# A change to a kernel

A Trainium2 kernel in raw Bass. Each change is traced through the code before it is run; then its result is given, and at the end why.

## The inputs

From the reference program:

~~~python
D_MODEL = 1024
BATCH = 1
SEQ = 256
DEPTH = 1
FOX_HEADS = 8
FOX_HEAD_DIM = 64
FOX_WIDTH = FOX_HEADS * FOX_HEAD_DIM
RET_HEADS = 4
RET_HEAD_DIM = 128
RET_WIDTH = RET_HEADS * RET_HEAD_DIM
MIX_WIDTH = FOX_WIDTH + RET_WIDTH
D_FF = 4 * D_MODEL
Q_BLOCK = 128
RET_CHUNK = 128
ROPE_BASE = 10000.0
EPS = 1e-6
N_MOD = 6
IN_COLS = 4 * FOX_WIDTH + FOX_HEADS + 4 * RET_WIDTH
DEPTH_2 = 2
NSA_HEADS = 8
NSA_KV_GROUPS = 2
NSA_HPG = NSA_HEADS // NSA_KV_GROUPS
NSA_HEAD_DIM = 64
NSA_WIDTH = NSA_HEADS * NSA_HEAD_DIM
NSA_KV_WIDTH = NSA_KV_GROUPS * NSA_HEAD_DIM
NSA_N_KV = 6
CMP_BLOCK = 32
CMP_STRIDE = 16
SEL_BLOCK = 64
SEL_TOP_N = 16
WINDOW = 512
NSA_QBLOCK = 64
POOL_WINDOWS = (2, 4, 8, 16)
POOL_GROUPS = len(POOL_WINDOWS)
POOL_WIDTH = D_MODEL - NSA_WIDTH
POOL_GROUP_DIM = POOL_WIDTH // POOL_GROUPS
A_IN = NSA_WIDTH + NSA_N_KV * NSA_KV_WIDTH + 3 * NSA_HEADS + POOL_WIDTH
GLA_HEADS = 4
GLA_KEY_WIDTH = D_MODEL // 2
GLA_VAL_WIDTH = D_MODEL
GLA_GATE_RANK = 16
def setup_inputs(seed=0):
    out = dict(first_inputs(seed))
    for name, value in second_inputs(seed + 1).items():
        if name != "x":
            out[name + "_2"] = value
    return out
def setup_inputs(seed=0):
    import zlib
    import numpy as np
    out = dict(_drawn_inputs(seed))
    spreads = {}
    factors = {'q_norm_gain': 8.0,
     'k_norm_gain': 8.0,
     'fox_out_gain': 8.0,
     'ret_out_gain': 7.239,
     'a_cmp_pos_2': 7.672,
     'a_cmp_b1_2': 54.69,
     'c_gate_b_2': 5.543}
    for name, (base, spread) in spreads.items():
        noise = np.random.default_rng([zlib.crc32(name.encode()), seed]).standard_normal(out[name].shape)
        drawn = base * np.exp(spread * noise) if base else spread * noise
        out[name] = __import__('jax').numpy.asarray(drawn.astype(out[name].dtype))
    for name, factor in factors.items():
        out[name] = (out[name] * factor).astype(out[name].dtype)
    return out
~~~

## The kernel

This version passes the check below. Parts that the changes do not touch are left out, as marked.

~~~python
from contextlib import ExitStack
import concourse.bass as bass
from concourse import mybir
F32 = mybir.dt.float32
F32R = mybir.dt.float32r
BF16 = mybir.dt.bfloat16
ACT = mybir.ActivationFunctionType
ALU = mybir.AluOpType
AX = mybir.AxisListType.X
P = 128
D = 1024
S = 256
NT = S // P
KC = D // P
# ... lines 15 to 19 left out
TW = 1024
RAW = 6
SPL = 6
LEAD = 3
BLK = 4
KPT = 2
# ... lines 26 to 31 stand in the diff
FF_COL = 2048
A_IN = [(512, 512), (0, 512), (1024, 280), (1304, 512)]
C_IN = [0, 512, 1024, 1536, 2048, 2560]
A16_COL = 3072
T_IN = 0
T_OUT = T_IN + BLK * len(W_IN)
T_MLP0 = T_OUT + 2 * BLK
T_AIN = T_MLP0 + MLP_TILES
T_AOUT = T_AIN + BLK * len(A_IN)
T_MLP1 = T_AOUT + 2 * BLK
T_CIN = T_MLP1 + MLP_TILES
T_COUT = T_CIN + BLK * len(C_IN)
T_MLP2 = T_COUT + 2 * BLK
T_END = T_MLP2 + MLP_TILES
# ... lines 46 to 65 left out
W_AT = [r for r, (kind, n) in enumerate(RAW_SEQ) if kind == "w"]
ADA_AT = [r for r, (kind, n) in enumerate(RAW_SEQ) if kind == "ada"]
def raw_full_at(r):
    return 16 * sum(2 if RAW_SEQ[a][0] == "ada" and RAW_SEQ[a][1] < ADA_FIRST else 1 for a in range(r % RAW, r + 1, RAW))
def raw_of(s):
    return W_AT[s]
# ... lines 72 to 85 left out
def constants():
# ... lines 87 to 117 left out
    for g, w in enumerate((2, 4, 8, 16)):
# ... lines 119 to 128 left out
def block_program(nc, dram, out):
    with ExitStack() as ctx:
# ... lines 131 to 135 left out
        whi = sb("whi", [P, SPL, TW], F32R)
        wlo = sb("wlo", [P, SPL, TW], F32R)
        x = sb("x", [P, NT, D])
        hT_hi = sb("hT_hi", [P, KC, S], F32R)
        hT_lo = sb("hT_lo", [P, KC, S], F32R)
# ... lines 141 to 145 left out
        uhi = sb("uhi", [P, 2, 512], F32R)
        ulo = sb("ulo", [P, 2, 512], F32R)
        sc = sb("sc", [P, 2, 512])
        pr = sb("pr", [P, 2, 512])
# ... lines 150 to 155 stand in the diff
        wsm2 = sb("wsm2", [P, KC, 32], F32R)
        lfT = sb("lfT", [16, S])
        cvec = sb("cvec", [P, 4, KC])
        pscale = sb("pscale", [P, 4])
# ... lines 160 to 183 left out
        raw_done = sem("raw_done")
        w_used = sem("w_used")
        half_done = sem("half_done")
        prod_done = sem("prod_done")
# ... lines 188 to 214 left out
        relu_done, uhi_done, ulo_done, usq, up_mm, up_tr = [sem(n) for n in (
            "relu_done", "uhi_done", "ulo_done", "usq", "up_mm", "up_tr")]
# ... lines 217 to 220 left out
        ct_tr, ct_done, cv_mm, pm_mm, pm_done, py_mm, pl_hi, pl_lo, at_w, on_hi, on_lo = [sem(n) for n in (
# ... lines 222 to 229 left out
        def bank(pb, t):
            if pb == 2:
                return AT[:, 2 + t, :]
            return PJ[:, 2 * (1 - pb if pb < 2 else pb % 2) + t, :]
        B_IN, B_OUT = 0, 8
        B_MLP0, B_AIN = 10, 12
        B_AOUT, B_MLP1, B_CIN = 16, 18, 20
# ... lines 237 to 261 left out
        def split_dst(n, j):
            if n in (1, 7) and j == 0:
                return u4(uhi), u4(ulo)
            return hT_hi[:, 4 * j:4 * j + 4, :], hT_lo[:, 4 * j:4 * j + 4, :]
# ... lines 266 to 268 left out
        GLA_E = [(sc[:, 0, :], sc[:, 1, :], pr[:, 0, :]), (prT[:, 0, :], prT[:, 1, :], pr[:, 1, :])]
# ... lines 270 to 272 left out
        def _(sp):
            def slot_wait(r):
                if r >= RAW:
                    sp.wait_ge(raw_done, r - RAW + 1)
# ... lines 277 to 280 left out
            def fetch_w(s, src, view=None):
                fetch(raw_of(s), src, view)
                r = raw_of(s) + 1
# ... lines 284 to 286 left out
            def fetch_ada(r):
# ... lines 288 to 296 left out
                else:
                    rows = slice(n % KC * P, (n % KC + 1) * P)
# ... lines 299 to 314 left out
            def fetch_mlp(w1, w2, s0):
                at = lambda v, n: bass.ds(v, n) if not isinstance(v, int) else slice(v, v + n)
                def up(j, half):
                    src = w1[half * 512:(half + 1) * 512, at(j * FFB, FFB)]
                    return src.rearrange("(k p) n -> p k n", p=P), w1_view
                def down(j, f):
                    return w2[at(j * FFB + f * P, P), :], None
                def steps(m):
                    return [down(m + 1, 0), down(m + 1, 1), up(m + 3, 0), up(m + 3, 1)]
                for k, f in enumerate([up(0, 0), up(0, 1), up(1, 0), up(1, 1), down(0, 0), down(0, 1), up(2, 0), up(2, 1)]):
                    fetch_w(s0 + k, *f)
                with sp.Fori(0, TURNS) as i:
                    for q in range(TURN):
                        for k, (src, view) in enumerate(steps(i * TURN + q)):
                            r = raw_of(s0 + 8 + 4 * q + k)
# ... lines 330 to 337 stand in the diff
            for r in range(4):
                fetch_ada(r)
            for q, (b, i) in enumerate(FIRST):
                fetch_w(T_IN + q, *proj_tile(dram["w_in"][0], i * KPT * P, W_IN[b]))
            for b, col in list(enumerate(W_IN))[FIRST_BLOCKS:]:
# ... lines 343 to 345 left out
            for b, (col, n) in enumerate(A_IN):
                fetch_block(dram["a_w_in_2"][0], T_AIN + BLK * b, col, n)
            fetch_out(dram["a_w_out_2"][0], T_AOUT, 512)
            fetch_mlp(dram["mlp_w1_2"][0], dram["mlp_w2_2"][0], T_MLP1)
            for b, col in enumerate(C_IN):
                fetch_block(dram["c_w_in_2"][0], T_CIN + BLK * b, col)
# ... lines 352 to 360 left out
        def _(pool):
# ... lines 362 to 421 left out
            pool.wait_ge(pl_lo, 4)
# ... lines 423 to 447 left out
        def _(act):
# ... lines 449 to 454 left out
            def hi_to(s1):
                while nxt[0] <= s1:
                    s = nxt[0]
                    r = raw_of(s)
                    act.wait_ge(raw_full[r % RAW], raw_full_at(r))
                    if s >= SPL:
                        act.wait_ge(w_used, s - SPL + 1)
                    nc.scalar.activation(whi[:, s % SPL, :], raw_slot(r), ACT.Copy).then_inc(hi_done, 1)
                    nxt[0] += 1
            def tiles(s0, s1, after, first=()):
                for s in range(s0, s1):
                    if s - s0 not in first:
                        hi_to(s + LEAD)
                    for step in after.get(s - s0, ()):
                        step()
                    hi_to(s + LEAD)
            def quarter_hi(n, q):
                t, j = QUARTERS[n][q]
                act.wait_ge(tr_done, units(n) + q + 1)
                if n in T_LAST and in_hT(n, j):
                    act.wait_ge(w_used, T_LAST[n])
# ... lines 476 to 498 left out
            def mlp(m, s0):
                j0 = m * MLP_STEPS
                def hi(k, i):
                    s, r = s0 + k, raw_of(s0 + k)
                    act.wait_ge(raw_full[r % RAW], i * (4 * TURN // RAW * 16) + raw_full_at(r))
                    act.wait_ge(w_used, i * (4 * TURN) + (s - SPL + 1))
                    nc.scalar.activation(whi[:, s % SPL, :], raw_slot(r), ACT.Copy).then_inc(hi_done, 1)
# ... lines 506 to 519 stand in the diff
                        act.wait_ge(up_mm, m + 1)
                        if m:
                            act.wait_ge(usq, j0)
                    else:
                        act.wait_ge(w_used, s0 + 2)
                    ins = nc.scalar.activation(pr[:, 0, t * FFB:(t + 1) * FFB], AT[:, 2 * t, 0:FFB], ACT.Relu)
                ins.then_inc(relu_done, 1)
                act.wait_ge(up_tr, m + 1)
                nc.scalar.activation(uhi[:, 0, :], AT[:, 3, :], ACT.Copy).then_inc(uhi_done, 1)
                hi_to(s0 + 7)
                relu(1)
                with act.Fori(0, TURNS) as i:
                    for q in range(TURN):
                        for k in range(4):
                            hi(8 + 4 * q + k, i)
                        relu(2 + q, i)
# ... lines 536 to 543 stand in the diff
            act.wait_ge(acc_zero, 2)
            for w in range(2):
                act.dma_start(acc[0:1, 0:2 * D].rearrange("a (g w c) -> a g w c", g=BLK, w=2)[:, :, w, :],
                              dram["b_ada"][:, w * D:(w + 1) * D].rearrange("a (g c) -> a g c", g=BLK)).then_inc(ld_bada, 16)
            act.wait_ge(ld_c, 16)
            nc.scalar.activation(cvec[:, 1, :], cvec[:, 0, :], ACT.Exp, scale=-1.0).then_inc(exp_c, 1)
            for t in range(NT):
                act.wait_ge(ld_x[t], 16)
                nc.scalar.activation(kT[:, t * D:(t + 1) * D], x[:, t, :], ACT.Square,
# ... lines 553 to 562 left out
            def h_quarter(g):
# ... lines 564 to 569 left out
                for k in (2 * g, 2 * g + 1):
                    c = 2 * g + k
                    how = dict(scale=modc[:, c + 2:c + 3], bias=modc[:, c:c + 1])
                    nc.scalar.activation(hT_hi[:, k, :], xT[:, k, :], ACT.Identity, **how).then_inc(h0_hi, 1)
                    if k >= 4:
                        act.wait_ge(h0_lo, k - 3)
                    nc.scalar.activation(pr[:, g % 2, S * (k % 2):S * (k % 2 + 1)], xT[:, k, :], ACT.Identity,
                                         **how).then_inc(h0_32, 1)
            hi_to(0)
            h_quarter(0)
            hi_to(2)
# ... lines 581 to 589 left out
            for g in range(1, BLK):
                hi_to(FIRST_BLOCKS * g + 1)
                h_quarter(g)
                hi_to(FIRST_BLOCKS * g + 2)
# ... lines 594 to 603 left out
            def head_squares(b):
                act.wait_ge(w_used, T_IN + 10 + b)
                for t in range(NT):
                    if b > 0:
                        act.wait_ge(sc_free, 2 * (b - 1) + t + 1)
                    nc.scalar.activation(sc[:, t, :], bank(b, t), ACT.Square).then_inc(sq_done, 1)
# ... lines 610 to 631 left out
            def block_out(pb, s_end, col, n=512, scale=1.0):
                act.wait_ge(w_used, s_end)
# ... lines 634 to 647 left out
            def fox_squares(t):
                act.wait_ge(at_out, t + 1)
                act.wait_ge(sc_free, 4 + t)
                nc.scalar.activation(sc[:, 0, :], proj[:, t, FQ:FQ + 512], ACT.Square).then_inc(sq_done, 1)
# ... lines 652 to 667 left out
            def gates_ln(b, col):
                act.wait_ge(w_used, T_IN + BLK * (b + 1))
# ... lines 670 to 718 left out
            def keys_out():
                act.wait_ge(w_used, T_AIN + 4)
                for t in range(NT):
# ... lines 722 to 725 left out
                    nc.scalar.activation(proj[:, t, 768:1024], bank(B_AIN, t)[:, 256:512], ACT.Copy)\
# ... lines 727 to 755 left out
            def u_out():
                act.wait_ge(w_used, T_AIN + 16)
                for t in range(NT):
                    nc.scalar.activation(proj[:, t, N_U:N_U + 512], bank(B_AIN + 3, t), ACT.Copy).then_inc(bank_free[1], 1)
# ... lines 760 to 764 left out
            def pooled_hi():
                for g in range(4):
                    act.wait_ge(py_mm, g // 2 + 1)
                    nc.scalar.activation(u4(uhi)[:, g, :], PJ[:, 2 + g // 2, (g % 2) * S:(g % 2 + 1) * S], ACT.Copy,
                                         scale=pscale[:, g:g + 1]).then_inc(pl_hi, 1)
            def nsa_hi(t):
                act.wait_ge(at_pv, PV_DONE[1][t])
                act.wait_ge(cv_mm, 1)
                act.wait_ge(w_used, T_AOUT)
                nc.scalar.activation(hT_hi[:, 0:4, rows_of(t)], AT[:, NSA_O[t], :].rearrange("p (c s) -> p c s", c=4),
                                     ACT.Copy).then_inc(on_hi, 1)
            tiles(T_AIN, T_AOUT, {
# ... lines 777 to 779 left out
                7: [lambda: block_out(B_AIN + 1, T_AIN + 8, 0, scale=0.125), hidden_bias],
# ... lines 781 to 783 left out
                11: [lambda: block_out(B_AIN + 2, T_AIN + 12, 1024, 280), branch_gates, lambda: exps(7), cmp_exp],
                12: [lambda: exps(8)],
                13: [lambda: nt_out(7, kT[0:64, 1536:2048]), cmp_out, lambda: exps(9)],
                14: [lambda: exps(10)],
                15: [u_out, lambda: exps(11), means_out, lambda: exps(12), pooled_hi, lambda: exps(13)],
            }, range(12, 15))
            tiles(T_AOUT, T_AOUT + 4, {
# ... lines 791 to 798 stand in the diff
            mlp(1, T_MLP1)
            act.wait_ge(ld_gla, 96)
            act.wait_ge(ffT_mm, 1)
            nc.scalar.activation(wsm2[:, :, 0:16], wsm[:, :, :], ACT.Copy).then_inc(wsm_hi_done, 1)
            hi_to(T_CIN + 1)
            for q in range(4):
                hi_to(T_CIN + 1 + q) if q in (1, 2) else None
# ... lines 806 to 809 left out
            def gla_ln():
                for t in range(NT):
                    act.wait_ge(z_abs, t + 1)
                    ins = nc.scalar.activation(pr[:, t, :], prT[:, t, :], ACT.Exp, scale=-1.0)
                link(ins)
                for t in range(NT):
                    nc.scalar.activation(prT[:, t, :], pr[:, t, :], ACT.Ln, bias=1.0).then_inc(z_ln, 1)
# ... lines 817 to 831 left out
            def gla_squares(t):
                act.wait_ge(go_mm, t + 1)
                for h in range(4):
                    c = slice(256 * (h % 2), 256 * (h % 2 + 1))
                    ins = nc.scalar.activation((sc, pr)[t][:, h // 2, c], AT[:, 2 * t + h // 2, c], ACT.Square,
# ... lines 837 to 839 left out
            def r_ln(j):
                act.wait_ge(w_used, T_CIN + 20 + 4 * j)
                gate_ln([bank(B_CIN + 4 + j, t) for t in range(NT)], [r_at(j, t) for t in range(NT)])
# ... lines 843 to 845 left out
            tiles(T_CIN, T_COUT, {
                3: [lambda: block_out(B_CIN, T_CIN + 4, 0, scale=P ** -0.5)], 4: [rank_out],
                5: [gla_ln], 7: [lambda: block_out(B_CIN + 1, T_CIN + 8, 512)],
                8: [lambda: gla_exps(0), lambda: gla_exps(1)], 9: [decays],
                11: [lambda: block_out(B_CIN + 2, T_CIN + 12, 1024)] + [lambda f=f: g_out(f) for f in range(3)],
                12: [lambda: g_out(3)], 15: [lambda: block_out(B_CIN + 3, T_CIN + 16, 1536)],
# ... lines 852 to 854 left out
                23: [lambda: hi_to(T_CIN + 27), lambda: r_ln(1), lambda: r_sig(1)],
            })
            tiles(T_COUT, T_COUT + 4, {
                2: [lambda: quarter_hi(7, 2), lambda: quarter_hi(7, 3)],
            })
            hi_to(T_MLP2 + 1)
# ... lines 861 to 865 left out
        def _(dve):
# ... lines 867 to 875 left out
            def lo_to(s1):
                raw_to(W_AT[s1 + 1] if s1 + 1 < T_END else len(RAW_SEQ))
            def raw_to(end):
                while nxt[0] < end:
                    r = nxt[0]
                    kind, n = RAW_SEQ[r]
                    if kind == "w":
                        dve.wait_ge(hi_done, n + 1)
                        tt(wlo[:, n % SPL, :], raw_slot(r), whi[:, n % SPL, :].bitcast(F32),
                           ALU.subtract).then_inc(raw_done, 1)
                    else:
                        dve.wait_ge(raw_full[r % RAW], raw_full_at(r))
                        before, last_ada[0] = last_ada[0], r
                        if n < ADA_FIRST:
# ... lines 890 to 896 left out
                            if q == 0:
                                if g >= 2:
                                    dve.wait_ge(mod_mm, g - 1)
                                ts(odd, raw_slot(r)[:, 512:], c, None, ALU.mult).then_inc(raw_done, 1)
                            else:
                                dve.wait_ge(raw_done, before + 1)
                                stt(odd, raw_slot(r)[:, 512:], c, odd, ALU.mult, ALU.add).then_inc(raw_done, 1)
                        else:
                            dve.wait_ge(raw_done, before + 1)
                            sums = acc[:, ADA_ORDER[n // KC] * D:(ADA_ORDER[n // KC] + 1) * D]
                            stt(sums, raw_slot(r), cvec[:, 3, n % KC:n % KC + 1], sums, ALU.mult, ALU.add)\
                                .then_inc(raw_done, 1)
                    nxt[0] += 1
            def tiles(s0, s1, after, first=()):
                for s in range(s0, s1):
                    if s - s0 not in first:
                        raw_to(raw_of(s + LEAD) + 1)
                    for step in after.get(s - s0, ()):
                        step()
                    lo_to(s + LEAD)
            def quarter_lo(n, q):
                t, j = QUARTERS[n][q]
                dve.wait_ge(hThi_done, units(n) + q + 1)
                hi, lo = split_dst(n, j)
                tt(lo[:, :, rows_of(t)], tr_bank(n, t, j).rearrange("p (c s) -> p c s", c=4),
                   hi[:, :, rows_of(t)].bitcast(F32), ALU.subtract).then_inc(hTlo_done, 1)
# ... lines 923 to 928 left out
            MLP_BANKS = (B_MLP0, B_MLP1, B_MLP2)
            mod = lambda i: acc[:, i * D:(i + 1) * D]
            half = lambda j: slice(512 * j, 512 * (j + 1))
            def product_wait(pb, t, h, s_end):
                if t == 0:
                    dve.wait_ge(prod_done, 2 * PROD[pb] + h + 1)
                elif pb in MLP_BANKS and h == 0:
                    dve.wait_ge(half_done, MLP_BANKS.index(pb) + 1)
                else:
                    dve.wait_ge(w_used, s_end[h])
            def add_gated(pb, t, h, s_end, gate):
                product_wait(pb, t, h, s_end)
                tmp = sc[:, h, :]
                xs = x[:, t, half(h)]
                ins = tt(tmp, bank(pb + h, t), gate[:, half(h)], ALU.mult)
# ... lines 944 to 946 left out
            def ln_half(n, pb, t, h, s_end):
                product_wait(pb, t, h, s_end)
                xs = x[:, t, half(h)]
                stt(xs, xs, ALPHA, bank(pb + h, t), ALU.mult, ALU.add).then_inc(bank_free[(pb + h) % 2], 1)
                dve.wait_ge(bank_free[(pb + h) % 2], 2 * ((pb + h) // 2) + t + 1)
                link(nc.vector.bn_stats(bn[:, t, 6 * h:6 * h + 6], xs))
            def ln_end(n, t, between=None):
                c = S_LN + 2 * n + t
                link(nc.vector.bn_aggr(bn[:, t, 12:14], bn[:, t, 0:12].rearrange("p (a b) -> p a b", a=2)))
                ts(stat[:, c:c + 1], bn[:, t, 13:14], LN_EPS, None, ALU.add).then_inc(var_ready, 1)
                dve.wait_ge(ld_row, 32 * (n + 1))
                for j in range(2):
                    xs = x[:, t, half(j)]
                    link(stt(xs, xs, bn[:, t, 12:13], rows[:, 0, half(j)], ALU.subtract, ALU.mult))
                    rstd_wait() if j == 0 else None
                    stt(xs, xs, rstd[:, c:c + 1], rows[:, 1, half(j)], ALU.mult, ALU.add).then_inc(src_ready, 1)
                    between() if j == 0 and between else None
# ... lines 964 to 970 stand in the diff
                ln_half(n, pb, 1, 0, s_end)
                quarter_lo(stage, 0)
                ln_half(n, pb, 1, 1, s_end)
                ln_end(n, 1, lambda: quarter_lo(stage, 1))
                quarter_lo(stage, 2)
                quarter_lo(stage, 3)
            def gate_min(k, z, e):
                dve.wait_ge(gt_ln, k + 1)
                return stt(e, z, 0.0, e, ALU.min, ALU.subtract).then_inc(gt_min, 1)
            def mlp(m, s0):
                j0 = m * MLP_STEPS
                def lo(k, i):
                    s, r = s0 + k, raw_of(s0 + k)
                    dve.wait_ge(hi_done, i * (4 * TURN) + (s + 1))
                    tt(wlo[:, s % SPL, :], raw_slot(r), whi[:, s % SPL, :].bitcast(F32), ALU.subtract)\
                        .then_inc(raw_done, 1)
                def square(j, i=None):
                    n = j0 + j
                    at = lambda v: v if i is None else i * TURN + v
                    dve.wait_ge(relu_done, at(n + 1))
                    if n >= 1:
                        dve.wait_ge(ulo_done, at(n))
# ... lines 993 to 999 stand in the diff
                lo_to(s0 + 3)
                dve.wait_ge(uhi_done, j0 + 1)
                tt(ulo[:, 0, :], AT[:, 3, :], uhi[:, 0, :].bitcast(F32), ALU.subtract).then_inc(ulo_done, 1)
                lo_to(s0 + 7)
                square(1)
                with dve.Fori(0, TURNS) as i:
                    for q in range(TURN):
                        for k in range(4):
                            lo(8 + 4 * q + k, i)
                        square(2 + q, i)
# ... lines 1010 to 1017 stand in the diff
            link(tt(cvec[:, 3, :], cvec[:, 2, :], cvec[:, 0, :], ALU.mult))
            for t in range(NT):
                dve.wait_ge(sq_done, t + 1)
                variance(S_N1 + t, 1, D)
            def h_low(g):
                for k in (2 * g, 2 * g + 1):
                    dve.wait_ge(h0_hi, k + 1)
                    dve.wait_ge(h0_32, k + 1)
                    tt(hT_lo[:, k, :], pr[:, g % 2, S * (k % 2):S * (k % 2 + 1)], hT_hi[:, k, :].bitcast(F32),
                       ALU.subtract).then_inc(h0_lo, 1)
# ... lines 1028 to 1034 left out
            tt(wsm2[:, :, 8:16], wsm[:, :, 0:8], wsm2[:, :, 0:8].bitcast(F32), ALU.subtract).then_inc(wsm_done, 1)
# ... lines 1036 to 1041 left out
            def ff_end():
                dve.wait_ge(ff_ln, 1)
                stt(lf[:, 4, :], lf[:, 0, :], 0.0, lf[:, 3, :], ALU.min, ALU.subtract).then_inc(ff_done, 1)
            def head_norm(b, col, sq0, between=None):
# ... lines 1046 to 1053 left out
                for t in range(NT):
                    c = col + 8 * t
                    rstd_wait()
                    tt(heads8(proj[:, t, FQ + 512 * b:FQ + 512 * (b + 1)]), heads8(bank(b, t)),
# ... lines 1058 to 1101 left out
            def rotate(b, dst, k):
                dve.wait_ge(w_used, T_IN + BLK * (b + 1))
# ... lines 1104 to 1134 left out
            def ret_gates():
                for t in range(NT):
                    o = proj[:, t, FK:FK + 512]
                    gate_min(2 + t, bank(7, t), proj[:, t, RG:RG + 512])
                    tt(o, o, bank(7, t), ALU.mult).then_inc(bank_free[1], 1)
# ... lines 1140 to 1145 left out
            tiles(T_IN, T_OUT, {
# ... lines 1147 to 1153 left out
                27: [lambda: decayed(0), lambda: decayed(1), lambda: quarter_lo(1, 0), lambda: quarter_lo(1, 1)],
# ... lines 1155 to 1157 left out
            tiles(T_OUT, T_OUT + 4, {
                1: [lambda: quarter_lo(1, 2), lambda: quarter_lo(1, 3)],
            })
            s_end = (T_OUT + 6, T_OUT + 8)
            def norm2_half(t, h, between=None):
                add_gated(B_OUT, t, h, s_end, mod(2)).then_inc(x_upd, 1)
# ... lines 1164 to 1179 left out
            lo_to(T_MLP0 - 1)
            norm2_half(0, 0)
            lo_to(T_MLP0)
            norm2_half(0, 1)
            norm2_end(0, lambda: lo_to(T_MLP0 + 1))
            norm2_half(1, 0, lambda: quarter_lo(2, 0))
            norm2_half(1, 1)
            norm2_end(1, lambda: quarter_lo(2, 1))
# ... lines 1188 to 1198 stand in the diff
            def block_keys():
                dve.wait_ge(ld_nsa, 48)
                dve.wait_ge(ld_nsm, 48)
                for i in range(2):
                    dve.wait_ge(nt_done, i + 1)
                    for a in range(2):
                        own = slice(64 * a, 64 * a + 64)
# ... lines 1206 to 1242 left out
            def cmp_max():
# ... lines 1244 to 1247 left out
                tt(csr, csr, wide(cred[:, 0, :], NCMP), ALU.subtract).then_inc(cs_sub, 1)
# ... lines 1249 to 1257 left out
            def weigh(n):
                br, t, heads = GROUPS[n]
                dve.wait_ge(at_exp, n + 1)
                h = slice(8 * br + heads[0], 8 * br + heads[-1] + 1)
# ... lines 1262 to 1265 left out
                p_ = pr[:, n % 2, :].rearrange("p (u k) -> p u k", u=len(heads))
                tt(p_, p_, wide(v, 512 // len(heads)), ALU.mult).then_inc(at_w, 1)
            def nsa_lo(t):
                dve.wait_ge(on_hi, t + 1)
                tt(hT_lo[:, 0:4, rows_of(t)], AT[:, NSA_O[t], :].rearrange("p (c s) -> p c s", c=4),
                   hT_hi[:, 0:4, rows_of(t)].bitcast(F32), ALU.subtract).then_inc(on_lo, 1)
            def pooled_lo():
                for g in range(4):
                    dve.wait_ge(pl_hi, 2 * (g // 2) + 2)
                    stt(u4(ulo)[:, g, :], PJ[:, 2 + g // 2, (g % 2) * S:(g % 2 + 1) * S], pscale[:, g:g + 1],
                        u4(uhi)[:, g, :].bitcast(F32), ALU.mult, ALU.subtract).then_inc(pl_lo, 1)
            tiles(T_AIN, T_AOUT, {
# ... lines 1278 to 1286 left out
            tiles(T_AOUT, T_AOUT + 4, {
                0: [lambda: maxima(14), lambda: probs_out(12), lambda: weigh(13)],
                1: [lambda: maxima(15), lambda: probs_out(13), lambda: weigh(14)],
                2: [lambda: maxima(16), lambda: probs_out(14), lambda: weigh(15)],
                3: [lambda: nsa_lo(0), lambda: maxima(17), lambda: probs_out(15), lambda: weigh(16)],
            }, range(4))
# ... lines 1293 to 1315 stand in the diff
                    dve.wait_ge(z_mm, t + 1)
                    link(tt(la(t), AT[:, 2 + t, :], acc[:, GB:GB + 512], ALU.add))
                    stt(prT[:, t, :], la(t), -1.0, la(t), ALU.mult, ALU.max).then_inc(z_abs, 1)
            def gla_log():
                for t in range(NT):
                    dve.wait_ge(z_ln, t + 1)
                    stt(la(t), la(t), 0.0, prT[:, t, :], ALU.min, ALU.subtract).then_inc(loga_done, 1)
# ... lines 1323 to 1353 left out
            logit = lambda j, t: bank(B_CIN + 4 + j, t)
# ... lines 1355 to 1368 left out
            def gla_norm(j, t):
                rstd_wait() if j == 0 else None
                for h in (2 * j, 2 * j + 1):
                    c = slice(256 * (h % 2), 256 * (h % 2 + 1))
# ... lines 1373 to 1387 left out
            tiles(T_CIN, T_COUT, {
# ... lines 1389 to 1391 left out
                22: [lambda: quarter_lo(7, 0), lambda: quarter_lo(7, 1)],
                23: [lambda: r_gain(1), norm_second, lambda: r_min(1), lambda: gated(1, 0), lambda: gated(1, 1)],
            })
            tiles(T_COUT, T_COUT + 4, {
                1: [lambda: quarter_lo(7, 2), lambda: quarter_lo(7, 3)],
# ... lines 1397 to 1399 left out
            for t in range(NT):
                for h in range(2):
                    ln_half(3, B_MLP2, t, h, (T_END, T_END))
                ln_end(3, t)
        @block.tensor
        def _(pe):
# ... lines 1406 to 1417 left out
            def three(o, a, b, hi, lo, start, stop):
                mm(o, a, hi, start=start, stop=False)
                mm(o, a, lo, start=False, stop=False)
                return mm(o, b, hi, start=False, stop=stop)
            def tile_part(o, s, t, hi, lo, k0, n=512, start=False, stop=False):
                for kk in range(KPT):
                    w = slice(512 * kk, 512 * kk + n)
                    ins = three(o[:, 0:n], hi[:, k0 + kk, rows_of(t)], lo[:, k0 + kk, rows_of(t)], whi[:, s % SPL, w],
                                wlo[:, s % SPL, w], start and kk == 0, stop and kk == KPT - 1)
# ... lines 1427 to 1430 left out
            def tile_of(pb, s0, i, n=512):
                s = s0 + i
                pe.wait_ge(raw_done, raw_of(s) + 1)
                for t in range(NT):
                    if i == 0:
                        bank_wait(pb, t)
                    ins = tile_part(bank(pb, t), s, t, hT_hi, hT_lo, KPT * i, n, i == 0, i == BLK - 1)
                ins.then_inc(w_used, 1)
            def first_block(pb, s0, stage, turn1):
                for t in range(NT):
# ... lines 1441 to 1443 left out
                    for i in range(BLK):
                        if i % 2 == 0:
                            pe.wait_ge(hTlo_done, units(stage) + 2 * t + i // 2 + 1)
                        if t == 0:
                            pe.wait_ge(raw_done, raw_of(s0 + i) + 1)
# ... lines 1449 to 1462 stand in the diff
                if t == 0:
                    pe.wait_ge(raw_done, raw_of(s) + 1)
                ins = tile_part(bank(pb + h, t), s, t, hT_hi, hT_lo, k0 + KPT * i, stop=i == 1)
                if t == NT - 1:
                    ins.then_inc(w_used, 1)
                elif i == 1:
                    ins.then_inc(prod_done, 1)
            def out_second(pb, s0, k0, done, ready, early, t0=0):
                for t in range(t0, NT):
                    pe.wait_ge(done, ready + t + 1)
                    for q in range(4):
                        if t == NT - 1 and q == 3:
                            early()
                        out_tile(pb, s0, k0, t, q)
            def small(n, done):
                for k in range(KC):
                    mm(AT[0:2 * n, 0, 0:S], wsm2[:, k, 0:2 * n], hT_hi[:, k, :], start=k == 0, stop=False,
                       skip_group_check=True)
                    ins = mm(AT[0:n, 0, 0:S], wsm2[:, k, 0:n], hT_lo[:, k, :], start=False, stop=k == KC - 1,
                             skip_group_check=True)
                ins.then_inc(done, 1)
            def mod_bcast(n, bank0):
                pe.wait_ge(raw_done, ADA_AT[KC * n + KC - 1] + 1)
# ... lines 1486 to 1490 left out
            def mlp(m, s0, pb, stage, src, early=None, spare=None):
                j0 = m * MLP_STEPS
                def up_first(t, half):
                    pe.wait_ge(hTlo_done, units(stage) + 2 * t + half + 1)
                    s = s0 + half
                    if t == 0:
                        pe.wait_ge(raw_done, raw_of(s) + 1)
                    for kk in range(4):
                        k = 4 * half + kk
                        w = slice(kk * FFB, (kk + 1) * FFB)
                        ins = three(AT[:, 2 * t, 0:FFB], hT_hi[:, k, rows_of(t)], hT_lo[:, k, rows_of(t)],
                                    whi[:, s % SPL, w], wlo[:, s % SPL, w], k == 0, k == KC - 1)
                    if t == NT - 1:
                        ins.then_inc(w_used, 1)
                    elif half == 1:
                        ins.then_inc(up_mm, 1)
                def turn_first():
                    pe.wait_ge(usq, j0 + 1)
                    for f in range(2):
                        for t in range(NT):
                            c = f * S + t * P
                            ins = nc.tensor.transpose(AT[:, 3, c:c + P],
                                                      pr[:, 1, t * FFB + f * P:t * FFB + (f + 1) * P], ident)
                    ins.then_inc(up_tr, 1)
                def up(j, k0, i=None, middle=None):
                    at = lambda v, d: v if i is None else i * d + v
                    if j0 + j >= 2:
                        pe.wait_ge(relu_done, at(j0 + j - 1, TURN))
                    for half in range(2):
                        s = s0 + k0 + half
                        pe.wait_ge(raw_done, at(raw_of(s) + 1, 4 * TURN))
                        if middle and half:
                            middle()
                        for kk in range(4):
                            k = 4 * half + kk
                            for f in range(2):
                                o = AT[:, j % 2, f * S:(f + 1) * S]
                                c = slice(kk * FFB + f * P, kk * FFB + (f + 1) * P)
                                first = k == 0 and f == 0
                                last = k == KC - 1
                                mm(o, whi[:, s % SPL, c], hT_hi[:, k, :], start=first, stop=False, skip_group_check=True)
                                mm(o, whi[:, s % SPL, c], hT_lo[:, k, :], start=False, stop=False, skip_group_check=True)
                                ins = mm(o, wlo[:, s % SPL, c], hT_hi[:, k, :], start=False, stop=last,
# ... lines 1534 to 1543 stand in the diff
                    for f in range(2):
                        s = s0 + k0 + f
                        pe.wait_ge(raw_done, at(raw_of(s) + 1, 4 * TURN))
                        for t in range(NT):
                            for h in range(2):
                                if first and f == 0:
                                    bank_wait(pb + h, t)
                                ins = down_part(j, s, f, t, h, first and f == 0)
                        ins.then_inc(w_used, 1)
# ... lines 1553 to 1559 left out
                up(1, 2, middle=turn_first)
                down(0, 4, first=True)
                with pe.Fori(0, TURNS) as i:
                    for q in range(TURN):
# ... lines 1564 to 1594 stand in the diff
                before = [g for g in range(0 if fox else NF, n) if S_BANK[g] == S_BANK[n]]
                if before:
                    pe.wait_ge(at_exp, before[-1] + 1)
                kw = P * (t + 1)
                for u, h in enumerate(heads):
                    rows = slice(0, 104) if fox else slice(0, 64)
# ... lines 1601 to 1606 left out
            def prob_transposes(n):
# ... lines 1608 to 1614 left out
                for c in range(4):
                    ins = nc.tensor.transpose(AT[:, 2, c * P:(c + 1) * P], pr[:, n % 2, c * P:(c + 1) * P], ident)
                ins.then_inc(at_tr, 1)
            def mixer(pb, s0, stage, turn1, cols, between):
                first_block(pb, s0, stage, turn1)
                for b, n in enumerate(cols):
# ... lines 1621 to 1631 left out
            def mod_sums(g):
                for k in range(2):
                    if k == 0:
                        pe.wait_ge(ada_even, 4 * (g + 1))
                    else:
                        pe.wait_ge(raw_done, ADA_AT[4 * g + 3] + 1)
# ... lines 1638 to 1759 left out
            for s, (b, i) in enumerate(FIRST):
                for t in range(NT):
                    if t == 0:
                        if b == 0:
                            pe.wait_ge(h0_lo, 2 * (i + 1))
                        pe.wait_ge(raw_done, raw_of(T_IN + s) + 1)
# ... lines 1766 to 1768 left out
                ins.then_inc(w_used, 1)
# ... lines 1770 to 1903 left out
                     pool_mix, lambda: V_(10), lambda: T_(11), lambda: S_(13)],
            }
            mixer(B_AIN, T_AIN, 3, quarters(3, from_x, (2, 3), [(mod_row, 8)]), [n for _, n in A_IN], between)
            between = {0: [lambda: V_(11), lambda: T_(12), lambda: S_(14)],
# ... lines 1908 to 1917 stand in the diff
            out_tile(B_AOUT, T_AOUT, 0, 0, 0)
            V_(15)
            T_(16)
            out_tile(B_AOUT, T_AOUT, 0, 0, 1)
            out_tile(B_AOUT, T_AOUT, 0, 0, 2)
            V_(16)
# ... lines 1924 to 1929 stand in the diff
                pe.wait_ge(wsm_done, 2)
                small(16, aT_mm)
            def gate_logits():
# ... lines 1933 to 1962 left out
            def gla_scores(t):
                pe.wait_ge(g_trd, 4)
                for h in range(4):
                    c = slice(h * S + t * P, h * S + (t + 1) * P)
# ... lines 1967 to 2033 left out
~~~

## The check

Each version is built for the chip and then run in the instruction-level simulator with its race detector on. The run must end, and the outputs must be finite and agree with the reference within bounds. A version can fail by a data race, a semaphore race, a deadlock, NaN or inf, wrong values, a read of memory that it has not written, or a refusal by the build. The simulator fills memory that was never written with NaN and refuses most reads of bytes that still belong to an earlier tile.

## Change 1, to the kernel above

~~~diff
--- before.py
+++ after.py
@@ -26,6 +26,7 @@
 FFB = 256
 MLP_STEPS = FF // FFB
 MLP_TILES = 4 * MLP_STEPS
+TAIL = (13, 14, 15)
 TURN = 6
 TURNS = 2
 W_IN = [0, 512, 1024, 1536, 2056, 2568, 3080, 3592]
@@ -150,6 +151,9 @@
         prT = sb("prT", [P, 2, 512])
         cst = sb("cst", [P, C_SBUF])
         tab = sb("tab", [P, 1536])
+        blocks4 = lambda a: a.rearrange("p (b s) -> p b s", b=4)
+        u_slot = lambda j: (blocks4(uhi[:, j % 2, :]), blocks4(ulo[:, j % 2, :])) if j < MLP_STEPS - 1 else \
+            (hT_hi[:, 0:4, P:], hT_lo[:, 0:4, P:])
         identb = sb("identb", [P, P], BF16)
         negb = sb("negb", [P, P], BF16)
         wsm = sb("wsm", [P, KC, 16])
@@ -330,8 +334,7 @@
                             sp.wait_ge(raw_done, i * (4 * TURN) + (r - RAW + 1))
                             dst = raw_slot(r)
                             sp.dma_start(dst if view is None else view(dst), src).then_inc(raw_full[r % RAW], 16)
-                for k, f in enumerate([down(13, 0), down(13, 1), up(15, 0), up(15, 1),
-                                       down(14, 0), down(14, 1), down(15, 0), down(15, 1)]):
+                for k, f in enumerate([up(15, 0), up(15, 1)] + [down(j, f) for j in TAIL for f in range(2)]):
                     fetch_w(s0 + MLP_TILES - 8 + k, *f)
             for t in range(NT):
                 sp.dma_start(x[:, t, :], dram["x"][0, rows_of(t), :]).then_inc(ld_x[t], 16)
@@ -506,14 +509,14 @@
                 def relu(j, i=None):
                     n = j0 + j
                     at = lambda v, d: v if i is None else i * d + v
-                    used = s0 + (2 + 2 * j if j < 2 else 4 * j)
+                    used = s0 + (2 + 2 * j if j < 2 else 4 * j if j < MLP_STEPS - 1 else MLP_TILES - 6)
                     act.wait_ge(w_used, at(used, 4 * TURN))
                     if n >= 1:
                         act.wait_ge(usq, at(n, TURN))
                         act.wait_ge(uhi_done, at(n, TURN))
                     nc.scalar.activation(pr[:, 0, :], AT[:, j % 2, :], ACT.Relu).then_inc(relu_done, 1)
                     act.wait_ge(relu_done, at(n + 1, TURN))
-                    nc.scalar.activation(uhi[:, j % 2, :], pr[:, 0, :], ACT.Square).then_inc(uhi_done, 1)
+                    nc.scalar.activation(u_slot(j)[0], blocks4(pr[:, 0, :]), ACT.Square).then_inc(uhi_done, 1)
                 hi_to(s0 + 3)
                 for t in range(NT):
                     if t == 0:
@@ -536,8 +539,9 @@
                 nxt[0] = s0 + MLP_TILES - 8
                 hi_to(s0 + MLP_TILES - 5)
                 relu(MLP_STEPS - 2)
+                hi_to(s0 + MLP_TILES - 3)
+                relu(MLP_STEPS - 1)
                 hi_to(s0 + MLP_TILES - 1)
-                relu(MLP_STEPS - 1)
             act.dma_start(cvec[:, 0, :], dram["c"].rearrange("a (k p) -> p (a k)", p=P),
                           allow_slow_non_contiguous=True).then_inc(ld_c, 16)
             act.dma_start(cst[:, 0:C_MIX], dram["const_c"][:, 0:C_MIX]).then_inc(ld_cst, 16)
@@ -791,8 +795,8 @@
                 0: [lambda: exps(14)], 1: [lambda: exps(15)], 2: [lambda: exps(16)],
                 3: [lambda: nsa_hi(0), lambda: exps(17)],
             }, range(4))
+            nsa_hi(1)
             hi_to(T_MLP1 + 1)
-            nsa_hi(1)
             for q in range(4):
                 quarter_hi(5, q)
                 hi_to(T_MLP1 + 3) if q == 1 else None
@@ -964,7 +968,7 @@
             def out_norm(n, pb, s_end, stage):
                 lo_to(s_end[1] - 1)
                 ln_half(n, pb, 0, 0, s_end)
-                lo_to(s_end[1])
+                lo_to(s_end[1]) if n else None
                 ln_half(n, pb, 0, 1, s_end)
                 lo_to(s_end[1] + 1)
                 ln_end(n, 0)
@@ -993,7 +997,8 @@
                     tt(pr[:, 1, :], pr[:, 0, :], pr[:, 0, :], ALU.mult).then_inc(usq, 1)
                     dve.wait_ge(usq, at(n + 1))
                     dve.wait_ge(uhi_done, at(n + 1))
-                    tt(ulo[:, j % 2, :], pr[:, 1, :], uhi[:, j % 2, :].bitcast(F32), ALU.subtract).then_inc(ulo_done, 1)
+                    hi, low = u_slot(j)
+                    tt(low, blocks4(pr[:, 1, :]), hi.bitcast(F32), ALU.subtract).then_inc(ulo_done, 1)
                 lo_to(s0 + 2)
                 dve.wait_ge(relu_done, j0 + 1)
                 tt(pr[:, 1, :], pr[:, 0, :], pr[:, 0, :], ALU.mult).then_inc(usq, 1)
@@ -1010,8 +1015,9 @@
                 nxt[0] = raw_of(s0 + MLP_TILES - 8)
                 lo_to(s0 + MLP_TILES - 5)
                 square(MLP_STEPS - 2)
+                lo_to(s0 + MLP_TILES - 3)
+                square(MLP_STEPS - 1)
                 lo_to(s0 + MLP_TILES - 1)
-                square(MLP_STEPS - 1)
             dve.wait_ge(exp_c, 1)
             link(ts(cvec[:, 1, :], cvec[:, 1, :], 1.0, None, ALU.add))
             link(nc.vector.reciprocal(cvec[:, 2, :], cvec[:, 1, :]))
@@ -1188,11 +1194,11 @@
             quarter_lo(2, 2)
             quarter_lo(2, 3)
             mlp(0, T_MLP0)
-            lo_to(T_AIN + 1)
             dve.wait_ge(mod_row, 8)
             for t in range(NT):
                 for h in range(2):
                     add_gated(B_MLP0, t, h, (T_AIN, T_AIN), mod(5)).then_inc(src_ready, 1)
+                lo_to(T_AIN + 1) if t == 0 else None
                 for j in range(2):
                     quarter_lo(3, 2 * t + j)
                 lo_to(T_AIN + 3)
@@ -1293,23 +1299,25 @@
             lo_to(T_AOUT + 7)
             probs_out(16)
             weigh(17)
-            lo_to(T_MLP1)
             probs_out(17)
-            lo_to(T_MLP1 + 1)
             nsa_lo(1)
             out_norm(0, B_AOUT, (T_AOUT + 6, T_AOUT + 8), 5)
             mlp(1, T_MLP1)
             dve.wait_ge(wsm_hi_done, 2)
             tt(wsm2[:, :, 16:32], wsm[:, :, :], wsm2[:, :, 0:16].bitcast(F32), ALU.subtract).then_inc(wsm_done, 1)
+            ln_half(1, B_MLP1, 0, 0, (T_CIN, T_CIN))
+            ln_half(1, B_MLP1, 0, 1, (T_CIN, T_CIN))
+            ln_end(1, 0)
+            ln_half(1, B_MLP1, 1, 0, (T_CIN, T_CIN))
+            lo_to(T_CIN)
+            quarter_lo(6, 0)
+            quarter_lo(6, 1)
             lo_to(T_CIN + 1)
-            for t in range(NT):
-                ln_half(1, B_MLP1, t, 0, (T_CIN, T_CIN))
-                ln_half(1, B_MLP1, t, 1, (T_CIN, T_CIN))
-                lo_to(T_CIN + 3) if t else None
-                ln_end(1, t)
-                quarter_lo(6, 2 * t)
-                quarter_lo(6, 2 * t + 1)
-                lo_to(T_CIN + 2)
+            ln_half(1, B_MLP1, 1, 1, (T_CIN, T_CIN))
+            lo_to(T_CIN + 2)
+            ln_end(1, 1, lambda: lo_to(T_CIN + 3))
+            quarter_lo(6, 2)
+            quarter_lo(6, 3)
             la = lambda t: acc[:, LOGA + 512 * t:LOGA + 512 * (t + 1)]
             def gla_abs():
                 for t in range(NT):
@@ -1449,14 +1457,15 @@
                         ins = tile_part(bank(pb, t), s0 + i, t, hT_hi, hT_lo, KPT * i, 512, i == 0, i == BLK - 1)
                         if t == NT - 1:
                             ins.then_inc(w_used, 1)
-            def out_first(pb, s0, q):
+            def out_first(pb, s0, q, tiles=range(NT)):
                 h, i = q // 2, q % 2
                 pe.wait_ge(raw_done, raw_of(s0 + q) + 1)
-                for t in range(NT):
+                for t in tiles:
                     if i == 0:
                         bank_wait(pb + h, t)
                     ins = tile_part(bank(pb + h, t), s0 + q, t, u4(uhi), u4(ulo), KPT * i, start=i == 0)
-                ins.then_inc(w_used, 1)
+                if t == NT - 1:
+                    ins.then_inc(w_used, 1)
             def out_tile(pb, s0, k0, t, q):
                 h, i = q // 2, q % 2
                 s = s0 + 4 + q
@@ -1534,10 +1543,10 @@
                                          skip_group_check=True)
                         ins.then_inc(w_used, 1)
                 def down_part(j, s, f, t, h, first=False, last=False):
-                    c = slice(f * S + t * P, f * S + (t + 1) * P)
+                    b = 2 * f + t
                     w = slice(512 * h, 512 * (h + 1))
-                    return three(bank(pb + h, t), uhi[:, j % 2, c], ulo[:, j % 2, c], whi[:, s % SPL, w],
-                                 wlo[:, s % SPL, w], first, last)
+                    hi, lo = u_slot(j)
+                    return three(bank(pb + h, t), hi[:, b, :], lo[:, b, :], whi[:, s % SPL, w], wlo[:, s % SPL, w], first, last)
                 def down(j, k0, i=None, first=False):
                     at = lambda v, d: v if i is None else i * d + v
                     pe.wait_ge(ulo_done, at(j0 + j + 1, TURN))
@@ -1564,31 +1573,27 @@
                         up(2 + q, 6 + 4 * q, i)
                         down(1 + q, 8 + 4 * q, i)
                 up(14, 54)
-                down(13, 56)
-                up(15, 58)
-                if spare:
-                    spare()
-                for t in range(NT):
-                    if t == 0:
-                        parts = [(j, f, h) for j in (14, 15) for h in range(2) for f in range(2)]
-                    else:
-                        parts = [(j, f, h) for h in range(2) for j in (14, 15) for f in range(2)]
-                    for j, f, h in parts:
-                        s = s0 + (60 if j == 14 else 62) + f
-                        last = j == MLP_STEPS - 1 and f == 1
-                        if t == 0 and h == 0:
-                            if f == 0:
-                                pe.wait_ge(ulo_done, j0 + j + 1)
-                            pe.wait_ge(raw_done, raw_of(s) + 1)
-                        elif t == NT - 1 and h == 1 and j == 14 and f == 1 and early:
-                            early()
-                        ins = down_part(j, s, f, t, h, last=last)
-                        if t == 0 and last:
-                            ins.then_inc(prod_done, 1)
-                        elif t == NT - 1 and h == 1:
-                            ins.then_inc(w_used, 1)
-                        elif t == NT - 1 and last:
-                            ins.then_inc(half_done, 1)
+                up(15, 56)
+                for t in range(NT):
+                    for j, h in [(13, 0), (13, 1), (14, 0), (15, 0), (14, 1), (15, 1)]:
+                        if spare and t == 0 and j == 14 and h == 0:
+                            spare()
+                        for f in range(2):
+                            s = s0 + MLP_TILES - 6 + 2 * TAIL.index(j) + f
+                            last = j == MLP_STEPS - 1 and f == 1
+                            if t == 0 and h == 0:
+                                if f == 0:
+                                    pe.wait_ge(ulo_done, j0 + j + 1)
+                                pe.wait_ge(raw_done, raw_of(s) + 1)
+                            elif t == NT - 1 and h == 1 and j == 14 and f == 1 and early:
+                                early()
+                            ins = down_part(j, s, f, t, h, last=last)
+                            if t == 0 and last:
+                                ins.then_inc(prod_done, 1)
+                            elif t == NT - 1 and h == 1:
+                                ins.then_inc(w_used, 1)
+                            elif t == NT - 1 and last:
+                                ins.then_inc(half_done, 1)
             def softmax_scores(n):
                 br, t, heads = GROUPS[n]
                 fox = n < NF
@@ -1908,10 +1913,9 @@
                        1: [lambda: V_(12), lambda: T_(13), lambda: S_(15)],
                        2: [lambda: V_(13), lambda: T_(14), lambda: S_(16)],
                        3: [lambda: V_(14), lambda: T_(15), lambda: S_(17)]}
+            pe.wait_ge(pl_lo, 4)
             for q in range(4):
-                if q == 0:
-                    pe.wait_ge(pl_lo, 4)
-                out_first(B_AOUT, T_AOUT, q)
+                out_first(B_AOUT, T_AOUT, q, range(NT) if q < 2 else (0,))
                 for step in between[q]:
                     step()
             pe.wait_ge(on_lo, 1)
@@ -1924,6 +1928,8 @@
             T_(17)
             out_tile(B_AOUT, T_AOUT, 0, 0, 3)
             V_(17)
+            for q in (2, 3):
+                out_first(B_AOUT, T_AOUT, q, (1,))
             out_second(B_AOUT, T_AOUT, 0, on_lo, 0, quarters(5, from_x, (0,), [(on_lo, 2)]), 1)
             mlp(1, T_MLP1, B_MLP1, 5, from_x, quarters(6, from_x, (0, 1)))
             def gate_inputs():
~~~

### Trace

1. Hunks in order.
- TAIL = (13, 14, 15) is added.
- `u_slot(j)` gives uhi/ulo slot j % 2 for j < 15, and `hT_hi[:, 0:4, P:]`, `hT_lo[:, 0:4, P:]` for j = 15.
- SP fetches the last eight MLP tiles as up 15, then down 13, 14, 15.
- ACT `relu`: `used` for j = 15 becomes MLP_TILES - 6, and the output goes to `u_slot`. The end order is hi 59, relu 14, hi 61, relu 15, hi 63.
- ACT before mlp(1): `nsa_hi(1)` moves ahead of `hi_to(T_MLP1 + 1)`.
- DVE `out_norm`: one `lo_to` only if n.
- DVE `square`: `ulo` through `u_slot`, with a new end order.
- DVE after mlp(0): `lo_to(T_AIN + 1)` moves after the t = 0 adds.
- DVE around A_OUT: `lo_to(T_MLP1)` and `lo_to(T_MLP1 + 1)` removed. The LN after mlp(1) is unrolled.
- PE: `out_first` takes tiles, `down_part` uses `u_slot`, the MLP tail is rewritten, and `out_first` q = 2, 3 for t = 1 is put after `V_(17)`.

2. MLP tile numbering. FF is 4096 (MLP_STEPS 16, MLP_TILES 64). The loops run up 2..13 and down 1..12 on tiles 6..53, and up(14, 54) takes 54 and 55. `up(15, 56)` takes 56 and 57, matching the fetch. The tail uses `s0 + MLP_TILES - 6 + 2 * TAIL.index(j) + f`: 58, 59 for j = 13, 60, 61 for 14, 62, 63 for 15. Fetch and use agree.

3. Does relu(15) overwrite hT while up(15) still reads it? It waits `w_used` at s0 + 58, which counts tiles 56 and 57, both incremented by up(15). DVE writes the hT_lo part after `relu_done` and `uhi_done` of j = 15, so it inherits that order. Slot 1 of uhi, holding j = 13, is no longer overwritten by j = 15. Shapes: `blocks4(pr[:, 0, :])` is [P, 4, 128], equal to hT_hi[:, 0:4, P:]; block b = 2f + t equals the old column f * S + t * P.

4. Six slots in the tail. Tiles 58..63 fill all of SPL = 6. The last, 63, needs w_used s0 + 58, met by up(15) before the tail. ACT hi 61 needs s0 + 56, and relu(14) needs the same. PE up(15) needs raw_done of tile 57, covered by `lo_to(s0 + MLP_TILES - 5)`. No circle there.

5. Tail signals. At t = 0, (15, 0) f = 1 and (15, 1) f = 1 give two prod_done. At t = 1, half_done comes once, at (15, 0) f = 1, and w_used comes at h = 1 for 58, 59, 60, 61, 62, 63 in order. `early()` sits after w_used s0 + 61. The next block's first tile needs s0 + 59, its second s0 + 60; both precede early(). So `lo_to(T_AIN + 1)` after the t = 0 adds can finish before the quarters. The `spare` body and the ADA placement are left out, so whether mod row 5 is ready there stays unknown.

6. Can the t = 1 quarters of the next stage overwrite hT[:, 0:4, P:] under j = 15's matmuls? For mlp(1), early is `quarters(6, from_x, (0, 1))`. As rows named t = 0 are outside P:, only later quarters touch that part. Their transposes follow the tail on PE, and the Trainium skill's TensorE page says matmuls complete in program order, so tr_done implies the tail ended.

7. A_OUT on PE. q = 0, 1 run both t and raise w_used to T_AOUT + 2. q = 2, 3 run t = 0 only, with no increment because of `if t == NT - 1`. The increments for T_AOUT + 2 and + 3 come after `V_(17)`. Tiles T_AOUT + 2..7 fill six slots, and T_AOUT + 7 needs w_used T_AOUT + 2, which is met. T_MLP1 = T_AOUT + 8 needs T_AOUT + 3, available only after V_(17). Hence the removed DVE `lo_to(T_MLP1)` before `probs_out(17)` and the ACT swap.

8. Does ACT produce whi for T_AOUT + 7 before `nsa_hi(1)`? The ACT `tiles(T_AOUT, T_AOUT + 4, ..., range(4))` skips the leading hi_to and ends each trip with `hi_to(s + LEAD)`. With LEAD = 3:
- s = T_AOUT: through T_AOUT + 3.
- s = T_AOUT + 2: through T_AOUT + 5.
- s = T_AOUT + 3: through T_AOUT + 6.

The next ACT statement is now `nsa_hi(1)`. Formerly it was `hi_to(T_MLP1 + 1)`, whose first trip converted T_AOUT + 7. So in the new order T_AOUT + 7 is converted only after nsa_hi(1). The body of `exps` is left out; nothing printed shows it converting tiles.

9. What does nsa_hi(1) wait for? `act.wait_ge(at_pv, PV_DONE[1][t])` with t = 1. The table is left out, but its meaning follows from use: it reads the output bank of t = 1. PE waits `on_lo, 1` before `V_(15)`, so t = 0 is complete before V_(15), and the groups 15, 16, 17 that follow accumulate t = 1. The count for t = 1 therefore needs V_(17).

10. Who needs T_AOUT + 7 before V_(17)? PE order: `out_tile(B_AOUT, T_AOUT, 0, 0, 2)`, `V_(16)`, `T_(17)`, `out_tile(B_AOUT, T_AOUT, 0, 0, 3)`, `V_(17)`. The last out_tile has s = T_AOUT + 4 + 3 = T_AOUT + 7 and t = 0, so it runs `pe.wait_ge(raw_done, raw_of(s) + 1)`. That increment is the DVE subtract, which waits `hi_done, n + 1` = T_AOUT + 8, an ACT increment. DVE also sits at the printed `lo_to(T_AOUT + 7)` ahead of `probs_out(16)`, `weigh(17)` and `probs_out(17)`, so it blocks there too.

11. The circle: ACT at nsa_hi(1) waits for V_(17). V_(17) stands behind out_tile q = 3 on PE. That waits for raw_done of T_AOUT + 7 from DVE. DVE waits for hi_done T_AOUT + 8. The only ACT instruction that gives it is in `hi_to(T_MLP1 + 1)`, behind nsa_hi(1) on the same in-order queue. No timing opens it.

12. Remaining: after mlp(1), `lo_to(T_CIN)` precedes quarter_lo(6, 0); T_CIN needs w_used s0 + 59, reached before early(). ACT there runs `hi_to(T_CIN + 1)` first, needing s0 + 60, also before early(). That part closes.

13. Weighing: the arithmetic, buffers and slots of the MLP tail hold. The swap on ACT strands the conversion of tile T_AOUT + 7 behind a wait that depends on it, on every schedule. The forecast is a hang in the A_OUT phase, with ACT, DVE and PE waiting on each other. The left-out bodies of `exps` and PV_DONE are the only doubt.

Verdict before the run: it deadlocks (chance of passing: 4 in 100).

### Result

The version deadlocked.

~~~text
DeadlockException: Deadlock detected!
simulate(): machine quiescent with 8 timeline(s) still parked — deadlock:
  Core 0: DVE waits for ACT, ACT waits for PE, PE waits for DVE.
  The program has branches, so an instruction said to be still to come may never run.
  Core 0: DVE is stuck at I-3892 (TensorTensor, kernel.py:888): hi_done (Sem106) is 127 and must be >= 128. ACT I-2122 (Activation, kernel.py:465) would add 1, but comes 3 instructions after I-2118, where ACT is stuck; 112 more instructions would add to it.
  Core 0: ACT is stuck at I-2118 (EventSemaphore, just before kernel.py:778): at_pv (Sem168) is 16 and must be >= 18. PE I-7110 (Matmult, kernel.py:1876) would add 1, but comes 4 instructions after I-7106, where PE is stuck; 1 more instruction would add to it.
  Core 0: PE is stuck at I-7106 (EventSemaphore, just before kernel.py:1876): at_trd (Sem167) is 16 and must be >= 17. DVE I-3895 (TensorCopy, kernel.py:1083) would add 1, but comes 2 instructions after I-3892, where DVE is stuck; 1 more instruction would add to it.
  Core 0: PL is stuck at I-1254 (TensorTensor, kernel.py:369): var_ready (Sem136) is 12 and must be >= 13. DVE I-3925 (TensorScalarPtr, kernel.py:960) would add 1, but comes 19 instructions after I-3892, where DVE is stuck; 9 more instructions would add to it.
  Core 0: SP is stuck at I-566 (DMACopy, kernel.py:284): raw_done (Sem107) is 175 and must be >= 176. DVE I-3892 (TensorTensor, kernel.py:888) would add 1, but DVE is stuck at it; 112 more instructions would add to
~~~

## Trying a fix

Step 11 found this circle: hi_done 127 of 128 is tile T_AOUT + 7, and ACT's at_pv wait of 18 is nsa_hi(1). Step 10's DVE clause decides: at_trd 16 of 17 likely parks PE at V_(16), before out_tile. The conversion must precede nsa_hi(1).

~~~diff
--- before.py
+++ after.py
@@ -796,4 +796,5 @@
                 3: [lambda: nsa_hi(0), lambda: exps(17)],
             }, range(4))
+            hi_to(T_AOUT + 7)
             nsa_hi(1)
             hi_to(T_MLP1 + 1)
~~~

Tile T_AOUT + 7 needs w_used T_AOUT + 2, given by out_first for q = 0 and 1, so DVE can pass to probs_out(16) and (17). Tiles T_MLP1 and T_MLP1 + 1 stay behind nsa_hi(1), since they need T_AOUT + 3 and T_AOUT + 4, raised after V_(17). No buffer is added. The risk is a later fault in mlp(1) or the new order at C_IN; their printed counts close, and the left-out helpers leave some doubt. Chance of passing: 85 in 100.

The patched version passed the check.

The pass confirms that converting T_AOUT + 7 before `nsa_hi(1)` opens the circle and that nothing later fails in the simulator; the patched version was not run on a chip. The patch cures the fault. It gives back one conversion's place ahead of `nsa_hi(1)`, while T_MLP1 and T_MLP1 + 1 stay behind it, as the change wanted. Placing the PE park in `V_(16)` rests on a left-out body, and the try said likely. No hunk was tested alone.

## Why change 1 failed

Deciding rule, from the code and the message: an engine cannot reach a later increment while its own queue is stopped. In the passing kernel `hi_to(T_MLP1 + 1)` stood before `nsa_hi(1)` and converted T_AOUT + 7 on its way.

A chip would hang too (not run): the waits are unsatisfiable, which the Trainium skill's page on debugging hangs names as a cause of hangs.

The trace in hindsight. The forecast was right, and by the right cause. Steps 8 to 11 decided it. Step 11 closes the circle through `out_tile` q = 3, a true dependency, but PE likely parked earlier, in `V_(16)`; step 10 touched this by placing `lo_to(T_AOUT + 7)` ahead of `probs_out(16)`. Step 9 inferred PV_DONE from use, and the reported threshold agrees with the last PV group being 17. Step 8's doubt about `exps` is settled by the reported hi_done. Steps 5 and 6 rest partly on left-out bodies (`spare`, `quarters`); the deadlocked run does not test them at mlp(1), but the patched version keeps those lines and passes the simulator.

To carry over. When a wait is moved ahead of a batched producer call such as `hi_to` on one queue, list every item that call used to produce, and check that none which now comes only after the wait is needed by another engine before it can satisfy that wait. An item that is needed only afterwards, as T_MLP1 is here, may stay behind it.
